# A change to a kernel

A Trainium2 kernel in Tile. Each change is traced through the code before it is run; then its result is given, and at the end why.

## The inputs

From the reference program:

~~~python
D_MODEL = 2048
BATCH = 1
SEQ = 256
DEPTH = 2
CHUNK = 64
Q_BLOCK = 128
N_A_LAYERS = DEPTH // 2
N_B_LAYERS = DEPTH - N_A_LAYERS
EPS = 1e-6
GLA_HEADS = 4
GLA_QK_DIM = D_MODEL // 2
GLA_V_DIM = D_MODEL
GLA_DK = GLA_QK_DIM // GLA_HEADS
GLA_DV = GLA_V_DIM // GLA_HEADS
GLA_GATE_RANK = 16
GLA_GATE_TAU = 16.0
GLA_IN_DIM = 2 * GLA_QK_DIM + 2 * GLA_V_DIM + GLA_GATE_RANK
SB_HEADS = 16
SB_HEAD_DIM = D_MODEL // SB_HEADS
SB_KV_HEADS = 4
SB_GROUP = SB_HEADS // SB_KV_HEADS
SB_KV_DIM = SB_KV_HEADS * SB_HEAD_DIM
D_FF = 4 * D_MODEL
kernel_name = "yoco_gla_stickbreaking_hybrid"
_first_inputs = setup_inputs
_narrow_inputs = setup_inputs
_drawn_inputs = setup_inputs
def setup_inputs(seed: int = 0) -> dict:
    key = jax.random.key(seed)
    ks = jax.random.split(key, 16)
    def nrm(k, shape, fan_in):
        return jax.random.normal(k, shape, jnp.float32) * (fan_in ** -0.5)
    def gain(k, shape):
        return 1.0 + 0.01 * jax.random.normal(k, shape, jnp.float32)
    return {
        "x": jax.random.normal(ks[0], (BATCH, SEQ, D_MODEL), jnp.float32),
        "norm1_g": gain(ks[1], (DEPTH, D_MODEL)),
        "norm2_g": gain(ks[2], (DEPTH, D_MODEL)),
        "gla_w_in": nrm(ks[3], (N_A_LAYERS, D_MODEL, GLA_IN_DIM), D_MODEL),
        "gla_w_gate_up": nrm(ks[4], (N_A_LAYERS, GLA_GATE_RANK, GLA_QK_DIM), GLA_GATE_RANK),
        "gla_b_gate": 0.1 * jax.random.normal(ks[5], (N_A_LAYERS, GLA_QK_DIM), jnp.float32),
        "gla_head_g": gain(ks[6], (N_A_LAYERS, GLA_DV)),
        "gla_w_out": nrm(ks[7], (N_A_LAYERS, GLA_V_DIM, D_MODEL), GLA_V_DIM),
        "kv_norm_g": gain(ks[8], (D_MODEL,)),
        "kv_w": nrm(ks[9], (D_MODEL, 2 * SB_KV_DIM), D_MODEL),
        "sb_w_q": nrm(ks[10], (N_B_LAYERS, D_MODEL, SB_HEADS * SB_HEAD_DIM), D_MODEL),
        "sb_w_out": nrm(ks[11], (N_B_LAYERS, SB_HEADS * SB_HEAD_DIM, D_MODEL), SB_HEADS * SB_HEAD_DIM),
        "mlp_w_up": nrm(ks[12], (DEPTH, D_MODEL, D_FF), D_MODEL),
        "mlp_w_down": nrm(ks[13], (DEPTH, D_FF, D_MODEL), D_FF),
        "final_g": gain(ks[14], (D_MODEL,)),
    }
def setup_inputs(seed=0):
    import zlib
    import numpy as np
    out = dict(_first_inputs(seed))
    spreads = {}
    factors = {'norm1_g': 4.491, 'norm2_g': 5.073, 'gla_head_g': 8.0, 'kv_norm_g': 8.0, 'final_g': 5.561}
    for name, (base, spread) in spreads.items():
        noise = np.random.default_rng([zlib.crc32(name.encode()), seed]).standard_normal(out[name].shape)
        drawn = base * np.exp(spread * noise) if base else spread * noise
        out[name] = __import__('jax').numpy.asarray(drawn.astype(out[name].dtype))
    for name, factor in factors.items():
        out[name] = (out[name] * factor).astype(out[name].dtype)
    return out
def setup_inputs(seed=0):
    out = dict(_narrow_inputs(seed))
    wider = {'norm2_g': 4.46, 'gla_head_g': 4.25, 'kv_norm_g': 9.81, 'final_g': 6.28}
    for name, times in wider.items():
        mean = out[name].mean()
        out[name] = (mean + times * (out[name] - mean)).astype(out[name].dtype)
    return out
def setup_inputs(seed=0):
    import zlib
    import numpy as np
    out = dict(_drawn_inputs(seed))
    spreads = {}
    factors = {}
    for name, (base, spread) in spreads.items():
        noise = np.random.default_rng([zlib.crc32(name.encode()), seed]).standard_normal(out[name].shape)
        drawn = base * np.exp(spread * noise) if base else spread * noise
        out[name] = __import__('jax').numpy.asarray(drawn.astype(out[name].dtype))
    for name, factor in factors.items():
        out[name] = (out[name] * factor).astype(out[name].dtype)
    return out
~~~

## The kernel

This version passes the check below.

~~~python
import math
from contextlib import ExitStack
import concourse.bass as bass
import concourse.tile as tile
from concourse import mybir
from concourse._compat import with_exitstack
F32 = mybir.dt.float32
F32R = mybir.dt.float32r
U32 = mybir.dt.uint32
AF = mybir.ActivationFunctionType
ALU = mybir.AluOpType
AX = mybir.AxisListType
P = 128
D = 2048
KT = D // P
T = 256
NT = T // P
FF = 8192
NQ = FF // D
CH = 512
NCH = D // CH
EPS = 1e-6
GLA_H = 4
DK = 256
DV = 512
TAU = 16.0
LEVELS = (64, 32, 16, 8, 4, 2, 1)
KVH = 4
GRP = 4
HD = 128
@with_exitstack
def yoco_kernel(ctx: ExitStack, tc: tile.TileContext, a: dict):
    nc = tc.nc
    V, S, PE = nc.vector, nc.scalar, nc.tensor
    S.preload_act_table_set("natural_log_exp_and_others")
    const = ctx.enter_context(tc.tile_pool(name="const", bufs=1))
    actp = ctx.enter_context(tc.tile_pool(name="actp", bufs=2))
    wraw = ctx.enter_context(tc.tile_pool(name="wraw", bufs=3))
    wsp = ctx.enter_context(tc.tile_pool(name="wsp", bufs=3))
    tmp = ctx.enter_context(tc.tile_pool(name="tmp", bufs=12))
    half = ctx.enter_context(tc.tile_pool(name="half", bufs=4))
    stat = ctx.enter_context(tc.tile_pool(name="stat", bufs=3))
    psB = ctx.enter_context(tc.tile_pool(name="psB", bufs=2, space=bass.MemoryType.PSUM))
    psA = ctx.enter_context(tc.tile_pool(name="psA", bufs=4, space=bass.MemoryType.PSUM))
    psM = ctx.enter_context(tc.tile_pool(name="psM", bufs=2, space=bass.MemoryType.PSUM))
    def t512(name, dt=F32):
        return tmp.tile([P, 512], dt, tag="t512", name=name)
    def t256(name):
        return half.tile([P, T], F32, tag="t256", name=name)
    def psm(name):
        return psM.tile([P, 512], F32, tag="psM", name=name)
    def act_tile(name, pool=None):
        return (pool or actp).tile([P, KT, 2 * T], F32R, tag="act", name=name)
    pending = []
    given = [0]
    def pump(n=1):
        for _ in range(n):
            while pending:
                try:
                    next(pending[0])
                    break
                except StopIteration:
                    pending.pop(0)
    def drain(n=None):
        while pending and (n is None or given[0] - len(pending) < n):
            pump()
    def give(gen):
        given[0] += 1
        pending.append(gen)
    def out_order(w):
        return [w[c, i] for c in (0, 1) for i in range(3)] + [w[c, 3] for c in (0, 1)] + \
            [w[c, i] for c in (2, 3) for i in range(4)]
    def mlp_order(up, down):
        r = []
        for q in range(NQ):
            r += [up[q * KT + f] for f in range(KT)]
            r += [down[q, c, i] for c in range(NCH) for i in range(4)]
        return r
    plan = []
    for hd in range(GLA_H):
        plan += [a["w_q"][2 * hd], a["w_q"][2 * hd + 1], a["w_k"][2 * hd], a["w_k"][2 * hd + 1]]
        if hd == 0:
            plan.append(a["w_a"])
        plan += [a["w_v"][hd, i] for i in range(4)] + [a["w_r"][hd, i] for i in range(4)]
    plan += out_order(a["w_out"])
    plan += mlp_order(a["w_up0"], a["w_down0"])
    plan += [a["w_sk"][n] for n in range(KVH)] + [a["w_sv"][0, i] for i in range(4)]
    plan += [a["w_sq"][f] for f in range(KT)]
    plan += out_order(a["w_so"])
    plan += mlp_order(a["w_up1"], a["w_down1"])
    state = {"n": 0, "raw": None, "place": None}
    ready = []
    def prefetch():
        i = state["n"]
        if i == 2 * len(plan):
            return
        state["n"] += 1
        if i % 2 == 0:
            raw = wraw.tile([P, 2048], F32, tag="raw", name="raw")
            if i < 4:
                for j in range(2):
                    nc.sync.dma_start(raw[:, j * 1024:(j + 1) * 1024], plan[i // 2][:, j * 1024:(j + 1) * 1024])
            else:
                nc.sync.dma_start(raw, plan[i // 2])
            state["raw"] = raw
        part = state["raw"][:, (i % 2) * 1024:(i % 2 + 1) * 1024]
        if state["place"] is None:
            wh = wsp.tile([P, 1024], F32R, tag="wh", name="wh")
            wl = wsp.tile([P, 1024], F32R, tag="wl", name="wl")
        else:
            wh, wl = state["place"].pop(0)
        S.copy(wh, part)
        V.tensor_tensor(wl, part, wh.bitcast(F32), op=ALU.subtract)
        ready.append((wh, wl))
    def next_half():
        while len(ready) < 3:
            n = len(ready)
            prefetch()
            if len(ready) == n:
                break
        return ready.pop(0)
    def unit_t(act, name, steps=1):
        ps = psB.tile([P, 512], F32, tag="psB", name=name)
        for kt in range(KT):
            if kt % 8 == 0:
                wh, wl = next_half()
            o = (kt % 8) * P
            first, last = kt == 0, kt == KT - 1
            def high():
                PE.matmul(ps, wh[:, o:o + P], act[:, kt, :], start=first, stop=last)
            def low():
                PE.matmul(ps[:, 0:T], wl[:, o:o + P], act[:, kt, 0:T], start=False, stop=False)
            if first:
                high()
                low()
            else:
                low()
                high()
            if kt % 8 == 7:
                pump(steps)
        return ps
    def joined(ps, out, rows=P):
        lo = t256("lo")
        S.copy(lo[0:rows], ps[0:rows, T:2 * T])
        V.tensor_tensor(out, ps[0:rows, 0:T], lo[0:rows], op=ALU.add)
    def banks(name):
        return [psA.tile([P, 512], F32, tag="psA", name=f"{name}{t}") for t in range(NT)]
    def half_n(pss, act, kt0, part, tiles=range(NT)):
        wh, wl = part
        for k in range(2):
            kt = kt0 + k
            o = k * CH
            for t in tiles:
                xh = act[:, kt, t * P:(t + 1) * P]
                xl = act[:, kt, T + t * P:T + (t + 1) * P]
                PE.matmul(pss[t], xh, wh[:, o:o + CH], start=kt == 0, stop=False)
                PE.matmul(pss[t], xl, wh[:, o:o + CH], start=False, stop=False)
                PE.matmul(pss[t], xh, wl[:, o:o + CH], start=False, stop=kt == KT - 1)
    def unit_n(pss, act, kg, steps=1):
        for i in range(2):
            half_n(pss, act, 4 * kg + 2 * i, next_half())
            pump(steps)
    def chunk_n(act, name):
        pss = banks(name)
        for kg in range(4):
            unit_n(pss, act, kg)
        return pss
    def rsqrt(u, out):
        n = u.shape[1]
        y = stat.tile([P, n], F32, tag=f"rs_y{n}", name="rs_y")
        z = stat.tile([P, n], F32, tag=f"rs_z{n}", name="rs_z")
        S.activation(y, u, AF.Ln)
        S.activation(y, y, AF.Exp, scale=-0.5)
        V.tensor_tensor(z, y, y, op=ALU.mult)
        V.tensor_tensor(z, z, u, op=ALU.mult)
        V.tensor_scalar(z, z, -0.5, 1.5, op0=ALU.mult, op1=ALU.add)
        V.tensor_tensor(out, y, z, op=ALU.mult)
    ident = const.tile([P, P], F32, name="ident")
    ones = const.tile([P, P], F32, name="ones")
    upper = const.tile([P, P], F32, name="upper")
    sbias = const.tile([P, P], F32, name="sbias")
    gains = const.tile([P, 5, KT], F32, name="gains")
    bgate = const.tile([P, 8], F32, name="bgate")
    gla = ExitStack()
    glap = gla.enter_context(tc.tile_pool(name="glap", bufs=1))
    lmask = glap.tile([P, len(LEVELS) * 64], F32, name="lmask")
    wgate = glap.tile([16, 1024], F32, name="wgate")
    headg = glap.tile([P, DV], F32, name="headg")
    scanm = glap.tile([P, 2 * T], F32, name="scanm")
    alow = glap.tile([16, T], F32, name="alow")
    def g512(kind, bufs, name):
        return glap.tile([P, 512], F32, tag=kind, name=name, bufs=bufs)
    h = const.tile([P, NT, D], F32, name="h")
    G_N1A, G_N2A, G_KV, G_N1B, G_N2B = range(5)
    nc.scalar.dma_start(gains, a["gains"])
    xg = act_tile("xg")
    xr = actp.tile([P, KT, T], F32, tag="act", name="xr")
    for j in range(4):
        nc.scalar.dma_start(xr[:, 4 * j:4 * j + 4], a["xT"][:, 4 * j:4 * j + 4])
    def split_in(kt):
        g = gains[:, G_N1A, kt:kt + 1]
        hi = xg[:, kt, 0:T]
        if kt % 4 == 1:
            V.tensor_scalar(hi, xr[:, kt], g, None, op0=ALU.mult)
        elif kt % 4 == 3:
            nc.gpsimd.tensor_scalar(hi, xr[:, kt], g, None, op0=ALU.mult)
        else:
            S.activation(hi, xr[:, kt], AF.Copy, scale=g)
        V.scalar_tensor_tensor(xg[:, kt, T:2 * T], xr[:, kt], g, hi.bitcast(F32), op0=ALU.mult, op1=ALU.subtract)
    prefetch()
    for kt in range(8):
        split_in(kt)
    prefetch()
    for kt in range(8, KT):
        split_in(kt)
    for t in range(NT):
        nc.scalar.dma_start(h[:, t], a["x"][t * P:(t + 1) * P])
    V.memset(ones, 1.0)
    V.memset(scanm, 1.0)
    V.memset(scanm.rearrange("p (a t) -> p a t", t=P)[:, :, 0:1], 0.0)
    nc.gpsimd.dma_start(ident, a["ident"])
    nc.gpsimd.dma_start(wgate, a["w_gate"])
    nc.gpsimd.dma_start(bgate, a["b_gate"])
    nc.gpsimd.dma_start(lmask, a["lmask"])
    nc.gpsimd.dma_start(headg, a["head_g"].partition_broadcast(P))
    nc.gpsimd.dma_start(upper, a["upper"])
    nc.gpsimd.dma_start(sbias, a["sbias"])
    def squares(ssq, c, tiles=range(NT)):
        for t in tiles:
            junk = t512("junk")
            S.activation(junk, h[:, t, c * CH:(c + 1) * CH], AF.Square, accum_out=ssq[:, t, c:c + 1])
    def rstd_of(ssq, out, n=NT):
        u = stat.tile([P, n], F32, tag=f"u{n}", name="u")
        V.reduce_sum(u, ssq, axis=AX.X)
        V.tensor_scalar(u, u, 1.0 / D, EPS, op0=ALU.mult, op1=ALU.add)
        rsqrt(u, out)
    def spread(col, out, scale):
        ps = psm("spread")
        for t in range(NT):
            dg = half.tile([P, P], F32, tag="dg", name="dg", bufs=2)
            V.tensor_scalar(dg, ident, col[:, t:t + 1], scale, op0=ALU.mult, op1=ALU.mult)
            PE.matmul(ps[:, t * P:(t + 1) * P], ones, dg, start=t == 0, stop=t == NT - 1,
                      skip_group_check=True)
        V.tensor_copy(out, ps[:, 0:T])
    def feed(c, targets):
        for j2 in range(2):
            ps = psm("tr")
            for j in range(2):
                f = c * 4 + j2 * 2 + j
                for t in range(NT):
                    PE.transpose(ps[:, j * T + t * P:j * T + (t + 1) * P], h[:, t, f * P:(f + 1) * P], ident)
            for j in range(2):
                f = c * 4 + j2 * 2 + j
                src = ps[:, j * T:(j + 1) * T]
                for act, gi in targets:
                    g = gains[:, gi, f:f + 1]
                    S.activation(act[:, f, 0:T], src, AF.Copy, scale=g)
                    V.scalar_tensor_tensor(act[:, f, T:2 * T], src, g, act[:, f, 0:T].bitcast(F32),
                                           op0=ALU.mult, op1=ALU.subtract)
    rstd0 = stat.tile([P, NT], F32, tag="rstd", name="rstd0")
    nrstd0 = stat.tile([P, NT], F32, tag="nrstd", name="nrstd0")
    rq2 = stat.tile([P, NT], F32, tag="rq2", name="rq2")
    rbc0 = const.tile([P, T], F32, tag="rbc", name="rbc0")
    def first_rstd():
        ssq0 = stat.tile([P, NT, NCH], F32, tag="ssq", name="ssq0")
        for c in range(NCH):
            squares(ssq0, c)
            yield
        rstd_of(ssq0, rstd0)
        V.tensor_tensor(rq2, rstd0, rstd0, op=ALU.mult)
        V.tensor_scalar(nrstd0, rstd0, -1.0, None, op0=ALU.mult)
        yield
        spread(rstd0, rbc0, 1.0)
    oT = act_tile("oT")
    def scores(hd, qT, kT, st, sx):
        cum = g512("cum", 2, "cum")
        ab = t512("ab")
        mn = t512("mn")
        psg = psm("gate")
        for f in range(2):
            ft = 2 * hd + f
            PE.matmul(psg[:, f * T:(f + 1) * T], wgate[:, ft * P:(ft + 1) * P], alow,
                      start=f == 0, stop=f == 1, skip_group_check=True)
        for f in range(2):
            ft = 2 * hd + f
            sl = slice(f * T, (f + 1) * T)
            S.activation(ab[:, sl], psg[:, sl], AF.Abs, bias=bgate[:, ft:ft + 1])
            V.tensor_scalar(mn[:, sl], psg[:, sl], bgate[:, ft:ft + 1], 0.0, op0=ALU.add, op1=ALU.min)
        yield
        S.activation(ab, ab, AF.Exp, scale=-1.0)
        S.activation(ab, ab, AF.Ln, bias=1.0)
        V.tensor_tensor(mn, mn, ab, op=ALU.subtract)
        yield
        V.tensor_tensor_scan(cum, scanm, mn, 0.0, op0=ALU.mult, op1=ALU.add)
        yield
        cumv = cum.rearrange("p (f t) -> p f t", f=2)
        e = t512("e0").rearrange("p (f t) -> p f t", f=2)
        V.tensor_tensor(e[:, :, 0:P], cumv[:, :, P - 1:P].broadcast_to([P, 2, P]), cumv[:, :, 0:P], op=ALU.subtract)
        V.tensor_copy(e[:, :, P:T], cumv[:, :, P:T])
        S.activation(e, e, AF.Exp, scale=1.0 / TAU)
        V.tensor_tensor(e[:, :, 0:P], e[:, :, 0:P], kT[:, :, 0:P], op=ALU.mult)
        V.tensor_tensor(e[:, :, P:T], e[:, :, P:T], qT[:, :, P:T], op=ALU.mult)
        yield
        psx = psm("cross")
        for i in range(3):
            for f in range(2):
                if i < 2:
                    lhs, rhs = kT[:, f, i * P:(i + 1) * P], qT[:, f, i * P:(i + 1) * P]
                else:
                    lhs, rhs = e[:, f, 0:P], e[:, f, P:T]
                PE.matmul(psx[:, i * P:(i + 1) * P], lhs, rhs, start=i == 0 and f == 0, stop=i == 2 and f == 1,
                          skip_group_check=True)
        for t in range(NT):
            V.tensor_tensor(st[t], psx[:, t * P:(t + 1) * P], ident, op=ALU.mult)
        S.copy(sx, psx[:, 2 * P:3 * P])
        yield
        for lv, s in enumerate(LEVELS):
            if lv % 4 == 0:
                ps = psm("lev").rearrange("p (l t c) -> p l t c", l=4, t=NT)
            n = min(4, len(LEVELS) - lv // 4 * 4)
            e = t512("e")
            ev = e.rearrange("p (a w s) -> p a w s", w=2, s=s)
            cv = cum.rearrange("p (a w s) -> p a w s", w=2, s=s)
            qv = qT.rearrange("p f t -> p (f t)").rearrange("p (a w s) -> p a w s", w=2, s=s)
            kv = kT.rearrange("p f t -> p (f t)").rearrange("p (a w s) -> p a w s", w=2, s=s)
            ref = cv[:, :, 0, s - 1:s].broadcast_to([P, 256 // s, s])
            V.tensor_tensor(ev[:, :, 0], ref, cv[:, :, 0], op=ALU.subtract)
            V.tensor_tensor(ev[:, :, 1], cv[:, :, 1], ref, op=ALU.subtract)
            S.activation(e, e, AF.Exp, scale=1.0 / TAU)
            V.tensor_tensor(ev[:, :, 0], ev[:, :, 0], kv[:, :, 0], op=ALU.mult)
            V.tensor_tensor(ev[:, :, 1], ev[:, :, 1], qv[:, :, 1], op=ALU.mult)
            for t in range(NT):
                for f in range(2):
                    et = e[:, f * T + t * P:f * T + (t + 1) * P]
                    PE.matmul(ps[:, lv % 4, t], et, et.rearrange("p (a w s) -> p a w s", w=2, s=s)[:, :, 1],
                              start=lv % 4 == 0 and t == 0 and f == 0, stop=lv % 4 == n - 1 and t == 1 and f == 1,
                              skip_group_check=True)
            yield
            if lv % 4 == n - 1:
                for l in range(n):
                    r = LEVELS[lv - n + 1 + l]
                    m = lmask[:, (lv - n + 1 + l) * 64:(lv - n + 2 + l) * 64].bitcast(U32)
                    for t in range(NT):
                        V.copy_predicated(st[t].rearrange("p (a w s) -> p a w s", w=2, s=r)[:, :, 1],
                                          m.rearrange("p (a s) -> p a s", s=r),
                                          ps[:, l, t].rearrange("p (a s) -> p a s", s=r))
                yield
    def outputs(hd, st, sx, vv, gs):
        for t in range(NT):
            po = psm("o")
            if t == 0:
                PE.matmul(po, st[0], vv[0], start=True, stop=True)
            else:
                PE.matmul(po, sx, vv[0], start=True, stop=False)
                PE.matmul(po, st[1], vv[1], start=False, stop=True)
            junk = t512("junk")
            so = stat.tile([P, 1], F32, tag="so", name="so")
            S.activation(junk, po, AF.Square, accum_out=so)
            yield
            V.tensor_scalar(so, so, rstd0[:, t:t + 1], 1.0 / DV, op0=ALU.mult, op1=ALU.mult)
            V.tensor_scalar(so, so, rstd0[:, t:t + 1], EPS, op0=ALU.mult, op1=ALU.add)
            fo = stat.tile([P, 1], F32, tag="fo", name="fo")
            rsqrt(so, fo)
            V.tensor_tensor(fo, fo, rstd0[:, t:t + 1], op=ALU.mult)
            V.scalar_tensor_tensor(gs[t], po, fo, gs[t], op0=ALU.mult, op1=ALU.mult)
            yield
        for j2 in range(2):
            ps = psm("otr")
            for j in range(2):
                for t in range(NT):
                    c = (j2 * 2 + j) * P
                    PE.transpose(ps[:, j * T + t * P:j * T + (t + 1) * P], gs[t][:, c:c + P], ident)
            f = hd * 4 + j2 * 2
            pv = ps.rearrange("p (j t) -> p j t", j=2)
            S.copy(oT[:, f:f + 2, 0:T], pv)
            V.tensor_tensor(oT[:, f:f + 2, T:2 * T], pv, oT[:, f:f + 2, 0:T].bitcast(F32), op=ALU.subtract)
            yield
    give(first_rstd())
    for hd in range(GLA_H):
        qT = g512("qk", 4, "qT").rearrange("p (f t) -> p f t", f=2)
        kT = g512("qk", 4, "kT").rearrange("p (f t) -> p f t", f=2)
        for dst in (qT, kT):
            for f in range(2):
                joined(unit_t(xg, "qk"), dst[:, f])
        if hd == 0:
            ps = unit_t(xg, "alow")
            drain()
            araw = t256("araw")
            joined(ps, araw[0:16], rows=16)
            V.tensor_tensor(alow, araw[0:16], rbc0[0:16], op=ALU.mult)
        st = [half.tile([P, P], F32, tag=f"st{t}", name=f"st{t}", bufs=2) for t in range(NT)]
        sx = half.tile([P, P], F32, tag="sx", name="sx", bufs=2)
        give(scores(hd, qT, kT, st, sx))
        ps = chunk_n(xg, "v")
        vv = [g512("vv", 2, f"v{t}") for t in range(NT)]
        for t in range(NT):
            V.tensor_scalar(vv[t], ps[t], rq2[:, t:t + 1], DK ** -0.5, op0=ALU.mult, op1=ALU.mult)
        ps = chunk_n(xg, "r")
        gs = [g512("gs", 3, f"gs{t}") for t in range(NT)]
        for t in range(NT):
            m = t512("m")
            l = t512("l")
            S.activation(m, ps[t], AF.Relu, scale=nrstd0[:, t:t + 1])
            S.activation(l, ps[t], AF.Abs, scale=rstd0[:, t:t + 1])
            S.activation(l, l, AF.Exp, scale=-1.0)
            S.activation(l, l, AF.Ln, bias=1.0)
            V.tensor_tensor(l, l, m, op=ALU.add)
            S.activation(l, l, AF.Exp, scale=-1.0)
            V.scalar_tensor_tensor(gs[t], ps[t], rstd0[:, t:t + 1], headg, op0=ALU.mult, op1=ALU.mult)
            V.tensor_tensor(gs[t], gs[t], l, op=ALU.mult)
        give(outputs(hd, st, sx, vv, gs))
    def out_proj(act, targets, ssq):
        def finish(c, ps):
            for t in range(NT):
                hc = h[:, t, c * CH:(c + 1) * CH]
                V.tensor_tensor(hc, ps[t], hc, op=ALU.add)
            feed(c, targets)
            squares(ssq, c)
        first = [banks("op") for _ in range(2)]
        for pss in first:
            for kg in range(3):
                drain(given[0] - 3 + kg)
                unit_n(pss, act, kg, 2)
        drain()
        for c, pss in enumerate(first):
            unit_n(pss, act, 3)
            finish(c, pss)
        for c in range(2, NCH):
            finish(c, chunk_n(act, "op"))
    def mlp(act, rstd2, ssq, after, last=None):
        for q in range(NQ):
            hT = act_tile("hT", actc if q % 2 else actp)
            for f in range(KT):
                ps = unit_t(act, "up")
                s = t256("s")
                joined(ps, s)
                y = t256("y")
                V.scalar_tensor_tensor(y, s, 0.0, s, op0=ALU.max, op1=ALU.mult)
                S.copy(hT[:, f, 0:T], y)
                V.tensor_tensor(hT[:, f, T:2 * T], y, hT[:, f, 0:T].bitcast(F32), op=ALU.subtract)
            for c in range(NCH):
                if q == NQ - 1 and c == NCH - 1 and last is not None:
                    last(hT)
                    return
                ps = chunk_n(hT, "dn")
                for t in range(NT):
                    hc = h[:, t, c * CH:(c + 1) * CH]
                    V.scalar_tensor_tensor(hc, ps[t], rstd2[:, t:t + 1], hc, op0=ALU.mult, op1=ALU.add)
                if q == NQ - 1:
                    squares(ssq, c)
                    after(c)
    def stats(name):
        return stat.tile([P, NT, NCH], F32, tag="ssq", name=name)
    def squared_rstd(ssq, name):
        r = stat.tile([P, NT], F32, tag="rstd", name=name)
        rstd_of(ssq, r)
        r2 = stat.tile([P, NT], F32, tag="rstd2", name=name + "2")
        V.tensor_tensor(r2, r, r, op=ALU.mult)
        return r, r2
    ssq = stats("ssq1")
    xm = act_tile("xm")
    out_proj(oT, [(xm, G_N2A)], ssq)
    _, r2 = squared_rstd(ssq, "rstd1")
    gla.close()
    actc = ctx.enter_context(tc.tile_pool(name="actc", bufs=1))
    ssq = stats("ssq2")
    holder = {}
    def feed_attention(c):
        if c == 0:
            holder["kv"] = act_tile("xkv")
            holder["q"] = act_tile("xq")
        feed(c, [(holder["kv"], G_KV), (holder["q"], G_N1B)])
    mlp(xm, r2, ssq, feed_attention)
    xkv, xq = holder["kv"], holder["q"]
    rstd, _ = squared_rstd(ssq, "rstd2")
    rbc = const.tile([P, T], F32, tag="rbc", name="rbc1")
    spread(rstd, rbc, HD ** -0.5)
    kTs = []
    for n in range(KVH):
        kn = const.tile([P, T], F32, name=f"kn{n}")
        joined(unit_t(xkv, "sk"), kn)
        kTs.append(kn)
    ps = chunk_n(xkv, "sv")
    vs = [const.tile([P, 512], F32, name=f"vs{t}") for t in range(NT)]
    for t in range(NT):
        V.tensor_scalar(vs[t], ps[t], rstd[:, t:t + 1], None, op0=ALU.mult)
    oT2 = act_tile("oT2", actc)
    bias4 = sbias.rearrange("p (o t) -> p o t", o=1).broadcast_to([P, GRP, P])
    def sticks(n, qs):
        for qt in range(NT):
            ws = []
            prev = None
            for kt in range(qt, -1, -1):
                pz = psm("z")
                PE.matmul(pz, kTs[n][:, kt * P:(kt + 1) * P], qs[qt], start=True, stop=True)
                rk = rstd[:, kt:kt + 1]
                z = t512("z")
                if kt == qt:
                    V.scalar_tensor_tensor(z.rearrange("p (g t) -> p g t", g=GRP),
                                           pz.rearrange("p (g t) -> p g t", g=GRP), rk, bias4,
                                           op0=ALU.mult, op1=ALU.add)
                else:
                    S.activation(z, pz, AF.Copy, scale=rk)
                yield
                ab = t512("ab")
                sp = t512("sp")
                S.activation(ab, z, AF.Abs)
                S.activation(ab, ab, AF.Exp, scale=-1.0)
                S.activation(ab, ab, AF.Ln, bias=1.0)
                S.activation(sp, z, AF.Relu)
                V.tensor_tensor(sp, sp, ab, op=ALU.add)
                yield
                pt = psm("tail")
                PE.matmul(pt, upper, sp, start=True, stop=prev is None)
                if prev is not None:
                    PE.matmul(pt, ones, prev, start=False, stop=True)
                V.tensor_tensor(z, z, pt, op=ALU.subtract)
                S.activation(z, z, AF.Exp)
                ws.append((kt, z))
                prev = sp
                yield
            po = psm("ao")
            for i, (kt, w) in enumerate(ws):
                PE.matmul(po, vs[kt][:, n * HD:(n + 1) * HD], w, start=i == 0, stop=i == len(ws) - 1)
            pv = po.rearrange("p (g t) -> p g t", g=GRP)
            dst = oT2[:, n * GRP:(n + 1) * GRP, qt * P:(qt + 1) * P]
            S.copy(dst, pv)
            V.tensor_tensor(oT2[:, n * GRP:(n + 1) * GRP, T + qt * P:T + (qt + 1) * P], pv, dst.bitcast(F32),
                            op=ALU.subtract)
            yield
    for n in range(KVH):
        qs = [t512(f"q{t}") for t in range(NT)]
        for g in range(GRP):
            ps = unit_t(xq, "sq", 2)
            s = t256("s")
            joined(ps, s)
            for t in range(NT):
                V.tensor_tensor(qs[t][:, g * P:(g + 1) * P], s[:, t * P:(t + 1) * P],
                                rbc[:, t * P:(t + 1) * P], op=ALU.mult)
        give(sticks(n, qs))
    ssq = stats("ssq3")
    xm2 = act_tile("xm2")
    out_proj(oT2, [(xm2, G_N2B)], ssq)
    _, r2 = squared_rstd(ssq, "rstd3")
    ssq = stats("ssq4")
    def scale_out(c):
        if c == 0:
            fg = actp.tile([P, D], F32, tag="act", name="fg")
            nc.gpsimd.dma_start(fg, a["final_g"].partition_broadcast(P))
            holder["fg"] = fg
        for t in range(NT):
            hc = h[:, t, c * CH:(c + 1) * CH]
            V.tensor_tensor(hc, hc, holder["fg"][:, c * CH:(c + 1) * CH], op=ALU.mult)
    mlp(xm2, r2, ssq, scale_out)
    rstd, _ = squared_rstd(ssq, "rstd4")
    for c in range(NCH):
        for t in range(NT):
            hc = h[:, t, c * CH:(c + 1) * CH]
            if t == 0:
                V.tensor_scalar(hc, hc, rstd[:, t:t + 1], None, op0=ALU.mult)
            else:
                S.activation(hc, hc, AF.Copy, scale=rstd[:, t:t + 1])
            nc.sync.dma_start(a["out"][t * P:(t + 1) * P, c * CH:(c + 1) * CH], hc)
def _stationary(w):
    import numpy as np
    k, f = w.shape
    return np.ascontiguousarray(
        w.reshape(k // P, P, f // P, P).transpose(2, 1, 0, 3).reshape(f // P, P, k)
    )
def _moving(w):
    import numpy as np
    k, f = w.shape
    return np.ascontiguousarray(
        w.reshape(k // 512, 4, P, f // CH, CH).transpose(3, 0, 2, 1, 4).reshape(f // CH, k // 512, P, 4 * CH)
    )
def _lay_out(i):
    import numpy as np
    r = {}
    x = np.ascontiguousarray(i["x"][0])
    r["x"] = x
    r["xT"] = np.ascontiguousarray(x.T.reshape(KT, P, T).transpose(1, 0, 2))
    w_in = i["gla_w_in"][0]
    r["w_q"] = _stationary(w_in[:, 0:1024])
    r["w_k"] = _stationary(w_in[:, 1024:2048])
    r["w_v"] = _moving(w_in[:, 2048:4096])
    r["w_r"] = _moving(w_in[:, 4096:6144])
    wide = np.zeros((D, P), np.float32)
    wide[:, 0:16] = w_in[:, 6144:6160]
    r["w_a"] = _stationary(wide)[0]
    r["w_gate"] = np.ascontiguousarray(i["gla_w_gate_up"][0])
    r["b_gate"] = np.ascontiguousarray(i["gla_b_gate"][0].reshape(8, P).T)
    r["head_g"] = np.ascontiguousarray(i["gla_head_g"][0])
    r["w_out"] = _moving(i["gla_w_out"][0])
    r["w_sk"] = _stationary(i["kv_w"][:, 0:512])
    r["w_sv"] = _moving(i["kv_w"][:, 512:1024])
    r["w_sq"] = _stationary(i["sb_w_q"][0])
    r["w_so"] = _moving(i["sb_w_out"][0])
    for n in range(2):
        r[f"w_up{n}"] = _stationary(i["mlp_w_up"][n])
        r[f"w_down{n}"] = np.stack([_moving(i["mlp_w_down"][n][q * D:(q + 1) * D]) for q in range(NQ)])
    g = [i["norm1_g"][0], i["norm2_g"][0], i["kv_norm_g"], i["norm1_g"][1], i["norm2_g"][1]]
    r["gains"] = np.ascontiguousarray(np.stack(g).reshape(5, KT, P).transpose(2, 0, 1))
    r["final_g"] = np.ascontiguousarray(i["final_g"])
    r["ident"] = np.eye(P, dtype=np.float32)
    at = np.arange(P)
    j, q = at[:, None], at[None, :]
    r["upper"] = (j >= q).astype(np.float32)
    r["sbias"] = np.where(j < q, 0.0, -1e30).astype(np.float32)
    lm = []
    for s in LEVELS:
        second = at[at // s % 2 == 1][None, :]
        lm.append((j // (2 * s) == second // (2 * s)) & (j // s % 2 == 0))
    r["lmask"] = np.concatenate(lm, 1).astype(np.float32)
    return r
def kernel(**inputs):
    import numpy as np
    import concourse.bacc as bacc
    from concourse.bass_utils import run_bass_kernel_spmd
    nc = bacc.Bacc("TRN2", target_bir_lowering=False, num_devices=1)
    arrays, args = {}, {}
    for name, arr in _lay_out({k: np.asarray(v) for k, v in inputs.items()}).items():
        arrays[f"in_{name}"] = arr
        args[name] = nc.dram_tensor(f"in_{name}", arr.shape, mybir.dt.from_np(arr.dtype), kind="ExternalInput").ap()
    args["out"] = nc.dram_tensor("out_0", (T, D), F32, kind="ExternalOutput").ap()
    with tile.TileContext(nc) as tc:
        yoco_kernel(tc, args)
    r = run_bass_kernel_spmd(nc, [arrays], core_ids=[0])
    return r.results[0]["out_0"].reshape(1, T, D)
~~~

## The check

Each version is built for the chip and then run in the instruction-level simulator with its race detector on. The run must end, and the outputs must be finite and agree with the reference within bounds. A version can fail by a data race, a semaphore race, a deadlock, NaN or inf, wrong values, a read of memory that it has not written, or a refusal by the build. The simulator fills memory that was never written with NaN and refuses most reads of bytes that still belong to an earlier tile. Tile gives a tile its slot at its first write; tiles of one tag take their slots in the order in which the code first writes them, while other ready work may be reordered; a deadlock over slots is found when the kernel is built. The race detector takes semaphore waits and drains, with what follows from them, as order. Queue order serves between TensorE's matmuls and transposes, except in the row-tile case below; on another engine it does not order a compute instruction's write after an earlier compute instruction's read, whatever the distance. It also counts as data races, when nothing orders them, two engines on one PSUM bank and 32-partition quadrant, reads included; two matmuls from different row tiles of one tiling mode into one bank and quadrant; and two Pool instructions in which different Q7 cores both read or both write the same 16 partitions, the cores being counted from each operand's start partition. A wait on an engine's compute instruction covers its earlier compute instructions. Most reads of SBUF or PSUM bytes last written under another tensor's name are refused, padding included.

## Change 1, to the kernel above

~~~diff
--- before.py
+++ after.py
@@ -6,6 +6,7 @@
 from concourse._compat import with_exitstack
 F32 = mybir.dt.float32
 F32R = mybir.dt.float32r
+U8 = mybir.dt.uint8
 U32 = mybir.dt.uint32
 AF = mybir.ActivationFunctionType
 ALU = mybir.AluOpType
@@ -78,39 +79,46 @@
         return r
     plan = []
     for hd in range(GLA_H):
-        plan += [a["w_q"][2 * hd], a["w_q"][2 * hd + 1], a["w_k"][2 * hd], a["w_k"][2 * hd + 1]]
+        qk = [a["w_q"][2 * hd], a["w_q"][2 * hd + 1], a["w_k"][2 * hd], a["w_k"][2 * hd + 1]]
         if hd == 0:
-            plan.append(a["w_a"])
-        plan += [a["w_v"][hd, i] for i in range(4)] + [a["w_r"][hd, i] for i in range(4)]
+            plan += [w[hd, i] for i in range(4) for w in (a["w_v"], a["w_r"])] + qk + [a["w_a"]]
+        else:
+            plan += qk + [w[hd, i] for w in (a["w_v"], a["w_r"]) for i in range(4)]
     plan += out_order(a["w_out"])
     plan += mlp_order(a["w_up0"], a["w_down0"])
     plan += [a["w_sk"][n] for n in range(KVH)] + [a["w_sv"][0, i] for i in range(4)]
     plan += [a["w_sq"][f] for f in range(KT)]
     plan += out_order(a["w_so"])
     plan += mlp_order(a["w_up1"], a["w_down1"])
-    state = {"n": 0, "raw": None, "place": None}
+    state = {"n": 0}
     ready = []
+    before, between = {}, {}
     def prefetch():
         i = state["n"]
         if i == 2 * len(plan):
             return
         state["n"] += 1
         if i % 2 == 0:
+            for todo in before.pop(i // 2, []):
+                todo()
             raw = wraw.tile([P, 2048], F32, tag="raw", name="raw")
-            if i < 4:
-                for j in range(2):
-                    nc.sync.dma_start(raw[:, j * 1024:(j + 1) * 1024], plan[i // 2][:, j * 1024:(j + 1) * 1024])
-            else:
-                nc.sync.dma_start(raw, plan[i // 2])
+            for lo, hi in ((0, 512), (512, 1024), (1024, 2048)) if i == 0 else ((0, 2048),):
+                nc.sync.dma_start(raw[:, lo:hi], plan[i // 2][:, lo:hi])
+                for todo in between.pop((i, hi), []):
+                    todo()
             state["raw"] = raw
         part = state["raw"][:, (i % 2) * 1024:(i % 2 + 1) * 1024]
-        if state["place"] is None:
+        last = i - 2 * len(plan) + 8
+        if last < 0:
             wh = wsp.tile([P, 1024], F32R, tag="wh", name="wh")
             wl = wsp.tile([P, 1024], F32R, tag="wl", name="wl")
         else:
-            wh, wl = state["place"].pop(0)
-        S.copy(wh, part)
-        V.tensor_tensor(wl, part, wh.bitcast(F32), op=ALU.subtract)
+            if last == 0:
+                state["stay"] = [act_tile(n).rearrange("p k t -> p (k t)") for n in ("stay_h", "stay_l")]
+            wh, wl = [b[:, last * 1024:(last + 1) * 1024] for b in state["stay"]]
+        for lo, hi in ((0, 512), (512, 1024)) if i == 0 else ((0, 1024),):
+            S.copy(wh[:, lo:hi], part[:, lo:hi])
+            V.tensor_tensor(wl[:, lo:hi], part[:, lo:hi], wh[:, lo:hi].bitcast(F32), op=ALU.subtract)
         ready.append((wh, wl))
     def next_half():
         while len(ready) < 3:
@@ -177,7 +185,8 @@
         V.tensor_tensor(out, y, z, op=ALU.mult)
     ident = const.tile([P, P], F32, name="ident")
     ones = const.tile([P, P], F32, name="ones")
-    upper = const.tile([P, P], F32, name="upper")
+    ones_r = const.tile([P, P], F32R, name="ones_r")
+    upper = const.tile([P, P], F32R, name="upper")
     sbias = const.tile([P, P], F32, name="sbias")
     gains = const.tile([P, 5, KT], F32, name="gains")
     bgate = const.tile([P, 8], F32, name="bgate")
@@ -186,45 +195,47 @@
     lmask = glap.tile([P, len(LEVELS) * 64], F32, name="lmask")
     wgate = glap.tile([16, 1024], F32, name="wgate")
     headg = glap.tile([P, DV], F32, name="headg")
-    scanm = glap.tile([P, 2 * T], F32, name="scanm")
+    scanm = glap.tile([P, 2 * T], U8, name="scanm")
     alow = glap.tile([16, T], F32, name="alow")
     def g512(kind, bufs, name):
         return glap.tile([P, 512], F32, tag=kind, name=name, bufs=bufs)
     h = const.tile([P, NT, D], F32, name="h")
     G_N1A, G_N2A, G_KV, G_N1B, G_N2B = range(5)
-    nc.scalar.dma_start(gains, a["gains"])
     xg = act_tile("xg")
     xr = actp.tile([P, KT, T], F32, tag="act", name="xr")
-    for j in range(4):
-        nc.scalar.dma_start(xr[:, 4 * j:4 * j + 4], a["xT"][:, 4 * j:4 * j + 4])
-    def split_in(kt):
-        g = gains[:, G_N1A, kt:kt + 1]
-        hi = xg[:, kt, 0:T]
-        if kt % 4 == 1:
-            V.tensor_scalar(hi, xr[:, kt], g, None, op0=ALU.mult)
-        elif kt % 4 == 3:
-            nc.gpsimd.tensor_scalar(hi, xr[:, kt], g, None, op0=ALU.mult)
-        else:
-            S.activation(hi, xr[:, kt], AF.Copy, scale=g)
-        V.scalar_tensor_tensor(xg[:, kt, T:2 * T], xr[:, kt], g, hi.bitcast(F32), op0=ALU.mult, op1=ALU.subtract)
-    prefetch()
-    for kt in range(8):
-        split_in(kt)
-    prefetch()
-    for kt in range(8, KT):
-        split_in(kt)
-    for t in range(NT):
-        nc.scalar.dma_start(h[:, t], a["x"][t * P:(t + 1) * P])
+    def take_in(lo, hi):
+        nc.sync.dma_start(xr[:, lo:hi], a["xT"][:, lo:hi])
+        for kt in range(lo, hi):
+            g = gains[:, G_N1A, kt:kt + 1]
+            top = xg[:, kt, 0:T]
+            if kt < 4 and kt % 2:
+                V.tensor_scalar(top, xr[:, kt], g, None, op0=ALU.mult)
+            else:
+                S.activation(top, xr[:, kt], AF.Copy, scale=g)
+            V.scalar_tensor_tensor(xg[:, kt, T:2 * T], xr[:, kt], g, top.bitcast(F32), op0=ALU.mult, op1=ALU.subtract)
+    def constants():
+        nc.sync.dma_start(ident, a["ident"])
+        nc.sync.dma_start(wgate, a["w_gate"])
+        nc.sync.dma_start(bgate, a["b_gate"])
+        nc.sync.dma_start(headg, a["head_g"].partition_broadcast(P))
+        nc.sync.dma_start(lmask, a["lmask"])
+        nc.sync.dma_start(sbias, a["sbias"])
+        up = half.tile([P, P], F32, tag="dg", name="up", bufs=2)
+        nc.sync.dma_start(up, a["upper"])
+        V.tensor_copy(upper, up)
+        V.tensor_copy(ones_r, ones)
+    nc.sync.dma_start(gains, a["gains"])
     V.memset(ones, 1.0)
-    V.memset(scanm, 1.0)
-    V.memset(scanm.rearrange("p (a t) -> p a t", t=P)[:, :, 0:1], 0.0)
-    nc.gpsimd.dma_start(ident, a["ident"])
-    nc.gpsimd.dma_start(wgate, a["w_gate"])
-    nc.gpsimd.dma_start(bgate, a["b_gate"])
-    nc.gpsimd.dma_start(lmask, a["lmask"])
-    nc.gpsimd.dma_start(headg, a["head_g"].partition_broadcast(P))
-    nc.gpsimd.dma_start(upper, a["upper"])
-    nc.gpsimd.dma_start(sbias, a["sbias"])
+    V.memset(scanm, 1)
+    V.memset(scanm.rearrange("p (a t) -> p a t", t=P)[:, :, 0:1], 0)
+    before[0] = [lambda: take_in(0, 2)]
+    between[0, 512] = [lambda: take_in(2, 4)]
+    before[2] = [lambda: take_in(4, 8)]
+    before[3] = [lambda: take_in(8, 12)]
+    before[4] = [lambda: take_in(12, 16)]
+    before[5] = [lambda: nc.sync.dma_start(h[:, 0], a["x"][0:P])]
+    before[6] = [lambda: nc.sync.dma_start(h[:, 1], a["x"][P:2 * P])]
+    before[7] = [constants]
     def squares(ssq, c, tiles=range(NT)):
         for t in tiles:
             junk = t512("junk")
@@ -273,7 +284,7 @@
         spread(rstd0, rbc0, 1.0)
     oT = act_tile("oT")
     def scores(hd, qT, kT, st, sx):
-        cum = g512("cum", 2, "cum")
+        cum = g512("cum", 1, "cum")
         ab = t512("ab")
         mn = t512("mn")
         psg = psm("gate")
@@ -375,39 +386,54 @@
             S.copy(oT[:, f:f + 2, 0:T], pv)
             V.tensor_tensor(oT[:, f:f + 2, T:2 * T], pv, oT[:, f:f + 2, 0:T].bitcast(F32), op=ALU.subtract)
             yield
-    give(first_rstd())
-    for hd in range(GLA_H):
+    def values(pss):
+        vv = [g512("vv", 3, f"v{t}") for t in range(NT)]
+        for t in range(NT):
+            V.tensor_scalar(vv[t], pss[t], rq2[:, t:t + 1], DK ** -0.5, op0=ALU.mult, op1=ALU.mult)
+        return vv
+    def gates(pss):
+        gs = [g512("gs", 4, f"gs{t}") for t in range(NT)]
+        for t in range(NT):
+            m = t512("m")
+            l = t512("l")
+            S.activation(m, pss[t], AF.Relu, scale=nrstd0[:, t:t + 1])
+            S.activation(l, pss[t], AF.Abs, scale=rstd0[:, t:t + 1])
+            S.activation(l, l, AF.Exp, scale=-1.0)
+            S.activation(l, l, AF.Ln, bias=1.0)
+            V.tensor_tensor(l, l, m, op=ALU.add)
+            S.activation(l, l, AF.Exp, scale=-1.0)
+            V.scalar_tensor_tensor(gs[t], pss[t], rstd0[:, t:t + 1], headg, op0=ALU.mult, op1=ALU.mult)
+            V.tensor_tensor(gs[t], gs[t], l, op=ALU.mult)
+        return gs
+    def queries_keys():
         qT = g512("qk", 4, "qT").rearrange("p (f t) -> p f t", f=2)
         kT = g512("qk", 4, "kT").rearrange("p (f t) -> p f t", f=2)
         for dst in (qT, kT):
             for f in range(2):
                 joined(unit_t(xg, "qk"), dst[:, f])
-        if hd == 0:
-            ps = unit_t(xg, "alow")
-            drain()
-            araw = t256("araw")
-            joined(ps, araw[0:16], rows=16)
-            V.tensor_tensor(alow, araw[0:16], rbc0[0:16], op=ALU.mult)
+        return qT, kT
+    give(first_rstd())
+    for hd in range(GLA_H):
         st = [half.tile([P, P], F32, tag=f"st{t}", name=f"st{t}", bufs=2) for t in range(NT)]
         sx = half.tile([P, P], F32, tag="sx", name="sx", bufs=2)
-        give(scores(hd, qT, kT, st, sx))
-        ps = chunk_n(xg, "v")
-        vv = [g512("vv", 2, f"v{t}") for t in range(NT)]
-        for t in range(NT):
-            V.tensor_scalar(vv[t], ps[t], rq2[:, t:t + 1], DK ** -0.5, op0=ALU.mult, op1=ALU.mult)
-        ps = chunk_n(xg, "r")
-        gs = [g512("gs", 3, f"gs{t}") for t in range(NT)]
-        for t in range(NT):
-            m = t512("m")
-            l = t512("l")
-            S.activation(m, ps[t], AF.Relu, scale=nrstd0[:, t:t + 1])
-            S.activation(l, ps[t], AF.Abs, scale=rstd0[:, t:t + 1])
-            S.activation(l, l, AF.Exp, scale=-1.0)
-            S.activation(l, l, AF.Ln, bias=1.0)
-            V.tensor_tensor(l, l, m, op=ALU.add)
-            S.activation(l, l, AF.Exp, scale=-1.0)
-            V.scalar_tensor_tensor(gs[t], ps[t], rstd0[:, t:t + 1], headg, op0=ALU.mult, op1=ALU.mult)
-            V.tensor_tensor(gs[t], gs[t], l, op=ALU.mult)
+        if hd == 0:
+            pv, pr = banks("v"), banks("r")
+            for kg in range(4):
+                unit_n(pv, xg, kg)
+                unit_n(pr, xg, kg)
+            drain()
+            vv = values(pv)
+            gs = gates(pr)
+            qT, kT = queries_keys()
+            araw = t256("araw")
+            joined(unit_t(xg, "alow"), araw[0:16], rows=16)
+            V.tensor_tensor(alow, araw[0:16], rbc0[0:16], op=ALU.mult)
+            give(scores(hd, qT, kT, st, sx))
+        else:
+            qT, kT = queries_keys()
+            give(scores(hd, qT, kT, st, sx))
+            vv = values(chunk_n(xg, "v"))
+            gs = gates(chunk_n(xg, "r"))
         give(outputs(hd, st, sx, vv, gs))
     def out_proj(act, targets, ssq):
         def finish(c, ps):
@@ -475,13 +501,14 @@
     rstd, _ = squared_rstd(ssq, "rstd2")
     rbc = const.tile([P, T], F32, tag="rbc", name="rbc1")
     spread(rstd, rbc, HD ** -0.5)
+    kvs = const.tile([P, 2048], F32, tag="kvs", name="kvs")
     kTs = []
     for n in range(KVH):
-        kn = const.tile([P, T], F32, name=f"kn{n}")
+        kn = kvs[:, n * T:(n + 1) * T]
         joined(unit_t(xkv, "sk"), kn)
         kTs.append(kn)
     ps = chunk_n(xkv, "sv")
-    vs = [const.tile([P, 512], F32, name=f"vs{t}") for t in range(NT)]
+    vs = [kvs[:, 1024 + t * 512:1536 + t * 512] for t in range(NT)]
     for t in range(NT):
         V.tensor_scalar(vs[t], ps[t], rstd[:, t:t + 1], None, op0=ALU.mult)
     oT2 = act_tile("oT2", actc)
@@ -509,15 +536,20 @@
                 S.activation(ab, ab, AF.Ln, bias=1.0)
                 S.activation(sp, z, AF.Relu)
                 V.tensor_tensor(sp, sp, ab, op=ALU.add)
+                hi, lo = t512("sp_h", F32R), t512("sp_l", F32R)
+                S.copy(hi, sp)
+                V.tensor_tensor(lo, sp, hi.bitcast(F32), op=ALU.subtract)
                 yield
                 pt = psm("tail")
-                PE.matmul(pt, upper, sp, start=True, stop=prev is None)
+                PE.matmul(pt, upper, hi, start=True, stop=False)
+                PE.matmul(pt, upper, lo, start=False, stop=prev is None)
                 if prev is not None:
-                    PE.matmul(pt, ones, prev, start=False, stop=True)
+                    PE.matmul(pt, ones_r, prev[0], start=False, stop=False)
+                    PE.matmul(pt, ones_r, prev[1], start=False, stop=True)
                 V.tensor_tensor(z, z, pt, op=ALU.subtract)
                 S.activation(z, z, AF.Exp)
                 ws.append((kt, z))
-                prev = sp
+                prev = hi, lo
                 yield
             po = psm("ao")
             for i, (kt, w) in enumerate(ws):
@@ -543,24 +575,34 @@
     out_proj(oT2, [(xm2, G_N2B)], ssq)
     _, r2 = squared_rstd(ssq, "rstd3")
     ssq = stats("ssq4")
-    def scale_out(c):
+    def scale_out(c, tiles=range(NT)):
         if c == 0:
-            fg = actp.tile([P, D], F32, tag="act", name="fg")
-            nc.gpsimd.dma_start(fg, a["final_g"].partition_broadcast(P))
+            fg = const.tile([P, D], F32, tag="kvs", name="fg")
+            nc.sync.dma_start(fg, a["final_g"].partition_broadcast(P))
             holder["fg"] = fg
-        for t in range(NT):
+        for t in tiles:
             hc = h[:, t, c * CH:(c + 1) * CH]
             V.tensor_tensor(hc, hc, holder["fg"][:, c * CH:(c + 1) * CH], op=ALU.mult)
-    mlp(xm2, r2, ssq, scale_out)
-    rstd, _ = squared_rstd(ssq, "rstd4")
-    for c in range(NCH):
+    def last(hT):
+        pss = banks("dn")
+        parts = [next_half() for _ in range(8)]
         for t in range(NT):
-            hc = h[:, t, c * CH:(c + 1) * CH]
-            if t == 0:
-                V.tensor_scalar(hc, hc, rstd[:, t:t + 1], None, op0=ALU.mult)
-            else:
-                S.activation(hc, hc, AF.Copy, scale=rstd[:, t:t + 1])
-            nc.sync.dma_start(a["out"][t * P:(t + 1) * P, c * CH:(c + 1) * CH], hc)
+            for i, part in enumerate(parts):
+                half_n(pss, hT, 2 * i, part, (t,))
+            hc = h[:, t, 3 * CH:4 * CH]
+            V.scalar_tensor_tensor(hc, pss[t], r2[:, t:t + 1], hc, op0=ALU.mult, op1=ALU.add)
+            squares(ssq, 3, (t,))
+            scale_out(3, (t,))
+            rt = stat.tile([P, 1], F32, tag="rlast", name="rlast")
+            rstd_of(ssq[:, t, :], rt, 1)
+            for c in range(NCH):
+                hc = h[:, t, c * CH:(c + 1) * CH]
+                if c % 4 != 2:
+                    V.tensor_scalar(hc, hc, rt, None, op0=ALU.mult)
+                else:
+                    S.activation(hc, hc, AF.Copy, scale=rt)
+                nc.sync.dma_start(a["out"][t * P:(t + 1) * P, c * CH:(c + 1) * CH], hc)
+    mlp(xm2, r2, ssq, scale_out, last)
 def _stationary(w):
     import numpy as np
     k, f = w.shape
~~~

### Trace

1. The hunks in order:
 - `U8` is added.
 - The plan for head 0 becomes v/r interleaved, then q/k, then `w_a`.
 - `prefetch` gains `before` and `between` callbacks, splits entry 0, and places the last eight halves in two "act" tiles, `stay_h` and `stay_l`.
 - `ones_r` is added, and `upper` becomes F32R.
 - `scanm` becomes uint8.
 - The loads of `xr`, `h` and the constants move into callbacks on the sync queue.
 - `cum` has 1 buffer, `vv` 3 and `gs` 4.
 - Head 0 runs v and r first, through `unit_n`.
 - `kvs` replaces `kn`/`vs` and later hosts `fg`.
 - `sticks` splits `sp` into hi and lo.
 - `last` replaces the output epilogue.

2. Plan against consumption for head 0. The plan starts `[w[hd, i] for i in range(4) for w in (a["w_v"], a["w_r"])]`, that is v0, r0, v1, r1 and so on. The loop calls `unit_n(pv, xg, kg)` and then `unit_n(pr, xg, kg)`, two halves each. The orders match over 16 halves. Then `queries_keys` takes 8 halves and `alow` takes 2, as `qk + [a["w_a"]]` supplies them. The four `psA` banks hold `pv` and `pr`. This closes.

3. When do the callbacks fire? `next_half` fills `ready` to 3 and pops one, so after call k, 2 + k halves have been prefetched and the highest index is i = k + 1. `before[n]` runs at i = 2n.
 - Call 1 prefetches i = 0, 1, 2, running `before[0]` and `between[0, 512]`, hence `take_in(0, 2)` and `take_in(2, 4)`.
 - `before[2]` (i = 4) runs at call 3, `before[3]` (i = 6) at call 5, `before[4]` (i = 8) at call 7.
 - `before[5]`, which loads `h[:, 0]`, has i = 10 and runs at call 9.
 - `before[6]`, which loads `h[:, 1]`, has i = 12 and runs at call 11.
 - `before[7]`, the constants, has i = 14 and runs at call 13.

4. Are the `xg` columns there in time? Calls 1 and 2 use kt 0–3 (kg = 0 of v), and `take_in` has covered 0–3 by call 1. Calls 3 and 4 are r with kg = 0, kt 0–3 again. Call 5 is v with kg = 1, kt 4–5, and `take_in(4, 8)` ran at call 3. Call 9 uses kt 8–9, loaded at call 5. Call 13 uses kt 12–13, loaded at call 7. This closes. `gains` is loaded directly before all of it.

5. Who writes `h` before its first read? The direct `nc.scalar.dma_start(h[:, t], ...)` lines are removed, and the only loads left are the callbacks at calls 9 and 11. The first reader is `first_rstd`, through `squares(ssq0, c)`: `S.activation(junk, h[:, t, c * CH:(c + 1) * CH], AF.Square, accum_out=...)`. Its generator is queued by `give(first_rstd())`, which stands before `for hd in range(GLA_H)`.

6. Does anything advance that generator early? `unit_n` ends each half with `pump(steps)`, with `steps=1`, and `pump` does `next(pending[0])`. At hd = 0, kg = 0, `unit_n(pv, xg, 0)` runs `half_n(..., next_half())` as call 1, then `pump(1)`. `pending` holds exactly `first_rstd`, so its body starts and emits `squares(ssq0, 0)` for t = 0 and t = 1. At that moment only i = 0, 1, 2 have been prefetched. `before[5]` and `before[6]` have not run, so no instruction that writes `h` has been emitted.

7. The next trips go the same way. Pumps after calls 2, 3 and 4 emit `squares` for c = 1, 2, 3. The pump after call 5 emits `rstd_of`, `rq2` and `nrstd0`. The pump after call 6 emits `spread(rstd0, rbc0, 1.0)`, which reads `ident` in `V.tensor_scalar(dg, ident, ...)`. `ident` is loaded only by `constants()` at call 13. The generator is finished by call 6, so the later `drain()` finds nothing to do.

8. Can scheduling mend this? Dependencies follow the traced order: a read of `h` traced ahead of its first DMA has no earlier writer to wait for, and the DMA traced later is ordered after the read. `h` also has no slot before its first write. In either form the squares read `h` before anything has written it. No schedule avoids it.

9. Other places, briefly. Space per partition after the change:
 - const: 4 × 512 + 512 (`ones_r`) + 320 + 32 + 16384 + 1024 + 8192 = 28512.
 - act 65536, raw 24576, wh/wl 24576, tmp 24576, half 8192.
 - glap: 1792 + 4096 + 2048 + 512 + 1024 + 2048 + 8192 + 6144 + 8192 = 34048.
 - That is 210016, plus stat (14 tags of 3 small tiles; 1344 if each is padded to 32 bytes), 211360.
 The Trainium skill's SBUF page gives about 208 KiB usable, 212992 bytes. It fits on that padding.

10. `stay_h` and `stay_l` are first written near the end of chunk 2 of the last quarter, since two halves are held ahead. The "act" slots then belong to `xm2`, last read by the q = 3 up products, and to the q = 2 `hT`, whose down products are done. `fg` has moved to `kvs`, so both slots are free. `last * 1024` runs 0 to 7168 inside 8192 columns. `ready` holds exactly halves 0 and 1 when `last(hT)` starts, so eight `next_half()` calls yield the right parts. This closes.

11. `half_n(pss, hT, 2 * i, part, (t,))` covers kt 0–15, with start at 0 and stop at 15. `squares(ssq, 3, (t,))` precedes `scale_out(3, (t,))`, so the norm is taken before the gain, as before. `ssq[:, t, :]` has all four columns by then.

12. In `sticks`, `hi` and `lo` are F32R, and `upper` and `ones_r` are F32R written by `V.tensor_copy` in `constants()`. 0 and 1 are exact, and hi + lo carries `sp`. The accumulation opens with `start=True` and closes on `prev is None` or on `prev[1]`. `kvs` is complete before `fg` takes its slot. No fault is seen here.

13. Weighing: the certain fault is the one in steps 5 to 8, met at the first pump of head 0: `squares` reads `h` before either load. The same kind follows with `ident` at call 6. Were such a read let through, NaN fill would spread through `rstd0`, but the cause is the unwritten read itself. The forecast is failure by a read of memory never written.

Verdict before the run: it reads memory that it has not written, or goes out of bounds (chance of passing: 4 in 100).

### Result

The version read memory that it had not written, or went out of bounds.

~~~text
RuntimeError: Attempt to read data for sbuf tensor h_101 (id: 18) accessed memory that's uninitialized
~~~

## Trying a fix

Steps 5 to 8 already found this. The message's `h_101` (id 18) is the const tile `h`, and the uninitialized read fits `squares(ssq0, 0)` at the pump after call 1, while its loads come at calls 9 and 11. Step 7's early `ident` read at call 6 is the same slip.

~~~diff
--- before.py
+++ after.py
@@ -413,5 +413,4 @@
                 joined(unit_t(xg, "qk"), dst[:, f])
         return qT, kT
-    give(first_rstd())
     for hd in range(GLA_H):
         st = [half.tile([P, P], F32, tag=f"st{t}", name=f"st{t}", bufs=2) for t in range(NT)]
@@ -420,4 +419,6 @@
             pv, pr = banks("v"), banks("r")
             for kg in range(4):
+                if kg == 3:
+                    give(first_rstd())
                 unit_n(pv, xg, kg)
                 unit_n(pr, xg, kg)
~~~

With the generator given at kg = 3, its first pump follows call 13, after both `h` loads and `constants()`. Four pumps emit the squares, and `drain()` emits the statistics and `spread` before `values` and `gates`. No tile is added, and pumps for later heads are unchanged. The remaining risk is a hidden fault: at head 1's `values` only 16 pumps have run, so the second output tile still reads `vv[0]` while three slots serve four tiles. Chance of passing: 85 in 100.

The patched version passed the check.

The run confirms that giving `first_rstd()` at `kg == 3` puts its reads behind the loads of `h` and `ident`; the patched version was not run on a chip. The patch cures the fault by order. It gives up only the chance to emit squares at calls 11 and 12, and leaves two steps to `drain()`. The pass shows no failure from the `vv` slots at head 1, which no run tested alone.

## Why change 1 failed

The deciding rule comes from the check's text and from the order of the code: bytes must be written before they are read, and Tile orders accesses as they are traced, so a read traced ahead of its writer has nothing to wait for. Before the change, the direct loads of `h` and `ident` stood before `give(first_rstd())` and protected these reads.

A chip's result would be unreliable as well: the code derives `rstd0` from the squares of whatever SBUF holds, and `rstd0` scales `gs` and, squared in `rq2`, `vv`.

The trace in hindsight. The trace's forecast was right, and steps 5, 6 and 7 decided it and hold. Recounted, the prefetch calls and the pump sequence agree with the code.

The early read of `ident` is also absent from the patched version. The pass there leaves the space, `stay_h` and F32R questions of steps 9 to 12 without a failure in the simulator. The trace did not count the pumps against the three `vv` slots at head 1; that order caused no failure either.

To carry over. When loads are moved into callbacks fired by a prefetch counter, count at which call each one runs, and compare that with the pump at which a queued generator reaches its first read of the same tile, and with any direct read of it.
